# A change to a kernel

A Trainium2 kernel in raw Bass. Each change is traced through the code before it is run; then its result is given, and at the end why.

## The inputs

From the reference program:

~~~python
D_MODEL = 2048
BATCH = 1
SEQ = 256
DEPTH = 1
DEC_BATCH = 1
DEC_SEQ = 64
PAST_LEN = 128
CHUNK = 64
Q_BLOCK = 128
D_FF = 5632
SSM_WIDTH = D_MODEL // 2
SSM_GROUP = 16
SSM_GROUPS = SSM_WIDTH // SSM_GROUP
SSM_STATE = 64
MLA_HEADS = 16
QK_NOPE = 128
QK_ROPE = 64
V_DIM = 128
Q_LORA = 768
KV_LORA = 512
ROPE_THETA = 10000.0
MEM_TOKENS = 256
MEM_HEADS = 4
MEM_HEAD_DIM = 128
MEM_WIDTH = MEM_HEADS * MEM_HEAD_DIM
N_BRANCHES = 3
IN_SPLITS = (SSM_WIDTH,
             SSM_WIDTH + Q_LORA,
             SSM_WIDTH + Q_LORA + KV_LORA,
             SSM_WIDTH + Q_LORA + KV_LORA + QK_ROPE,
             SSM_WIDTH + Q_LORA + KV_LORA + QK_ROPE + MEM_WIDTH)
IN_COLS = IN_SPLITS[-1] + N_BRANCHES * D_MODEL
RMS_EPS = 1e-6
NEG_INF = -1e30
MLA_SCALE = (QK_NOPE + QK_ROPE) ** -0.5
MEM_SCALE = MEM_HEAD_DIM ** -0.5
kernel_name = "chunk_causal_s5_mla_memory_hybrid_step"
~~~

The reference program's inputs, by name, type and shape:

~~~text
x_prompt: float32 [1, 256, 2048]
x_sample: float32 [1, 64, 2048]
cache_kv_latent: float32 [1, 1, 128, 512]
cache_k_rope: float32 [1, 1, 128, 64]
cache_mem_k: float32 [1, 1, 256, 4, 128]
cache_mem_v: float32 [1, 1, 256, 4, 128]
state_ssm_re: float32 [1, 1, 64, 64]
state_ssm_im: float32 [1, 1, 64, 64]
mem_prompt: float32 [1, 256, 2048]
ffn1_norm: float32 [1, 2048]
ffn1_w_gate: float32 [1, 2048, 5632]
ffn1_w_up: float32 [1, 2048, 5632]
ffn1_w_down: float32 [1, 5632, 2048]
mix_norm: float32 [1, 2048]
w_in: float32 [1, 2048, 9024]
q_norm: float32 [1, 768]
w_uq: float32 [1, 768, 3072]
kv_norm: float32 [1, 512]
w_uk: float32 [1, 512, 2048]
w_uv: float32 [1, 512, 2048]
ssm_a_re: float32 [1, 64, 64]
ssm_a_im: float32 [1, 64, 64]
ssm_log_dt: float32 [1, 64]
ssm_b_re: float32 [1, 64, 64, 16]
ssm_b_im: float32 [1, 64, 64, 16]
ssm_c_re: float32 [1, 64, 16, 64]
ssm_c_im: float32 [1, 64, 16, 64]
ssm_d: float32 [1, 64, 16]
ssm_w_glu: float32 [1, 1024, 1024]
ssm_b_glu: float32 [1, 1024]
mem_norm: float32 [1, 2048]
w_mem_k: float32 [1, 2048, 512]
w_mem_v: float32 [1, 2048, 512]
w_br_ssm: float32 [1, 1024, 2048]
w_br_mla: float32 [1, 2048, 2048]
w_br_mem: float32 [1, 512, 2048]
w_out: float32 [1, 2048, 2048]
ffn2_norm: float32 [1, 2048]
ffn2_w_gate: float32 [1, 2048, 5632]
ffn2_w_up: float32 [1, 2048, 5632]
ffn2_w_down: float32 [1, 5632, 2048]
final_norm: float32 [2048]
~~~

## The kernel

This version passes the check below. Parts that the changes do not touch are left out, as marked.

~~~python
from contextlib import ExitStack, contextmanager
import numpy as np
import concourse.bass as bass
from concourse import mybir
F32 = mybir.dt.float32
F32R = mybir.dt.float32r
ACT = mybir.ActivationFunctionType
ALU = mybir.AluOpType
AX_X = mybir.AxisListType.X
P = 128
D = 2048
KD = D // P
N_P, N_S = 256, 64
N = N_P + N_S
# ... lines 15 to 20 left out
NOPE, HEADS, MEM_HEADS, HD = 128, 16, 4, 128
# ... lines 22 to 27 left out
MLA_SCALE = (NOPE + ROPE) ** -0.5
# ... lines 29 to 40 left out
C_ID, C_PERM, C_COS, C_SIN, C_HALF, C_MASK = 0, 128, 256, 576, 896, 1024
C_COLS = 1280
S_ARE, S_AIM, S_LDT, S_H0RE, S_H0IM = range(5)
(V_ZRE, V_LRE, V_ZIM, V_LIM, V_NZRE, V_NLRE, V_L2RE, V_L2IM, V_R4, V_C1, V_S1, V_R, V_DT, V_AR, V_PH, V_PS, V_PC,
 V_K, V_INV, V_T, V_NR) = range(21)
FFN_CH = 24 * FFN_BLOCKS
CH_MEM = 0
CH_FFN1 = CH_MEM + 16
CH_Z = CH_FFN1 + FFN_CH
Z_CHUNKS = 46
CH_MLA = CH_Z + Z_CHUNKS
CH_GLU = CH_MLA + 4 * 12
CH_MERGE = CH_GLU + 8
CH_FFN2 = CH_MERGE + 4 * 48
CH_END = CH_FFN2 + FFN_CH
TD_FFN1, TD_MERGE, TD_FFN2 = 0, 3 * FFN_BLOCKS, 3 * FFN_BLOCKS + 3 * 4
GR_MEM = (0, 0)
GR_FFN1 = (1, 1)
GR_Z = (1 + 33, 1 + 33)
GR_MLA = (GR_Z[0] + 8, GR_Z[1] + 1)
PD_MLA = 2
GR_GLU = (GR_MLA[0] + 32, GR_MLA[1])
GR_MERGE = (GR_GLU[0] + 4, GR_GLU[1])
GR_FFN2 = (GR_MERGE[0] + 20, GR_MERGE[1] + 20)
GR_END = (GR_FFN2[0] + 33, GR_FFN2[1] + 33)
SQ = {"ffn1": 0, "mix": 8, "q": 16, "kv": 19, "ffn2": 21, "fin": 29}
SA = {"ffn1": 0, "mix": 7, "q": 14, "kv": 16, "ffn2": 17, "fin": 24}
PAIRS = {"ffn1": 8, "mix": 8, "q": 3, "kv": 2, "ffn2": 8, "fin": 8}
AP = {"mem": 0, "ffn1": 8, "mix": 16, "q": 24, "kv": 27, "mix2": 29, "ffn2": 37}
# ... lines 70 to 76 stand in the diff
    pcols=[0, 128, 384],
    turns=[(0, 0, 6, 0), (1, 0, 6, 128), (1, 128, 6, 256), (2, 0, 7, 0), (2, 128, 7, 128)],
    turned=384, pv_bank=7,
    pv=[(0, 0, 256, 0, True, False), (1, 256, 128, 128, False, True),
        (2, 384, 64, 256, True, False), (3, 448, 64, 256, False, True)],
    scale=MLA_SCALE)
MEM_ATT = dict(
    tiles=[(0, 0, 128, 0, 256, 4, 0), (128, 0, 128, 0, 256, 4, 256), (192, 64, 64, 256, 256, 5, 0)],
    pcols=[0, 256, 512],
    turns=[(0, 0, 6, 0), (1, 0, 6, 128), (0, 128, 6, 256), (1, 128, 6, 384), (2, 0, 7, 0), (2, 128, 7, 128)],
    turned=512,
    pv=[(0, 0, 256, 0, True, False), (1, 256, 256, 0, False, True),
        (2, 512, 64, 256, True, False), (3, 576, 64, 256, False, True)],
    pv_bank=7, scale=MEM_SCALE)
def build(nc, t_in, t_out):
    with ExitStack() as ctx:
        def psum(name, shape):
            return ctx.enter_context(nc.psum_tensor(name, shape, F32))
        def sem(name):
            return ctx.enter_context(nc.semaphore(name))
        BASE = 16512
        END = nc.sbuf_usable_end
        class Region:
            def __init__(self, at):
                self.at = at
            def take(self, name, cols, dt=F32):
                shape = [P] + (list(cols) if isinstance(cols, (list, tuple)) else [cols])
                size = 4
                for c in shape[1:]:
                    size *= c
                t = nc.alloc_sbuf_tensor_at(name, shape, dt, offset=self.at)
                self.at += (size + 31) // 32 * 32
                assert self.at <= END, (name, self.at, END)
                return t
        R = Region(BASE)
        const = R.take("const", C_COLS)
# ... lines 113 to 120 left out
        rstd = R.take("rstd", N)
        rstd_mix = R.take("rstd_mix", N)
        mean = R.take("mean", N)
# ... lines 124 to 153 left out
        mkT = V.take("mkT", [MEM_HEADS, 512])
# ... lines 155 to 165 left out
        qmT = Z.take("qmT", [MEM_HEADS, N])
# ... lines 167 to 191 left out
        op = ops[0]
        S = Region(at)
        s_t2 = Region(v0 + 71680 - 1312).take("s_t2", [S_IT, BLKS])
        elh = S.take("elh", [2, 2, S_TILES, 8])
        sw = S.take("sw", [8, S_IT, 16])
        pq = S.take("pq", [2, T_BLK, 2, S_IT, 16])
        bp = S.take("bp", [2, S_IT, T_BLK, 32])
        uph = S.take("uph", [6, 2, S_TILES])
        e_t = S.take("e_t", [2, S_TILES, 4])
        assert S.at <= v0 + 71680 - 1312
        scratch = nc.dram_tensor("s5_operators", (S_STEPS, P, OP_COLS), F32, kind="Internal").ap()
        T = Region(v0 + 71680)
        mhi = T.take("mhi", [4, N], F32R)
        mlo = T.take("mlo", [4, N], F32R)
        L = Region(h0)
        cqhi = L.take("cqhi", [6, N], F32R)
        lathi = L.take("lathi", [4, 512], F32R)
        kr = L.take("kr", [2, KEYS])
        qrope = L.take("qrope", [4, N])
        cqlo = L.take("cqlo", [6, N], F32R)
        latlo = L.take("latlo", [4, 512], F32R)
        over_at = lambda a: CH_MLA - 8 + (a - 1) % 20480 // 2560 + 1
        CQHI_FREE = [over_at(2560 * (p + 1)) for p in range(3)]
        LATHI_FREE = over_at(7680 + 8192)
        CQLO_FREE = over_at(24576 + 7680)
        LATLO_FREE = over_at(32256 + 8192)
        assert L.at <= v0
# ... lines 219 to 224 stand in the diff
        assert K1.at <= v0 + 40960
        ymla = Region(v0).take("ymla", [HEADS, N])
        K2 = Region(v0 + 40960)
        vv = K2.take("vv", [4, WIN])
        mla_pT = K2.take("mla_pT", 512)
        mla_p = [mla_p0, K2.take("mla_p1", 640)]
        past = K2.take("past", [4, PAST])
        latf = K2.take("latf", [4, N])
        assert K2.at <= v0 + 61440
        rstd_kv = Region(v0 + 51200).take("rstd_kv", N)
        U = Region(v0 + 20480)
        yshi = U.take("yshi", [8, N], F32R)
        yslo = U.take("yslo", [8, N], F32R)
        gyhi = Region(v0 + 71680).take("gyhi", [8, N], F32R)
        gylo = Region(n0).take("gylo", [8, N], F32R)
        sgl = Region(v0 + 20480).take("sgl", [8, N])
        yalo = Region(v0).take("yalo", [HEADS, N], F32R)
        y = Region(v0).take("y", [8, 2, N])
        yahi = Region(v0 + 40960).take("yahi", [HEADS, N], F32R)
        banks = psum("banks", [P, 8, 512])
        fin_rs = banks[:, 1, 0:N]
        mem_acc = banks[:, 7].rearrange("p (h n) -> p h n", h=2)
        const_in = sem("const_in")
        gains_in = sem("gains_in")
        x_in = [sem(f"x_in{q}") for q in range(4)]
        s5p_in = sem("s5p_in")
        mem_in = [sem(f"mem_in{q}") for q in range(5)]
# ... lines 252 to 263 left out
        half_free = [sem("half0_free"), sem("half1_free")]
# ... lines 265 to 268 left out
        mem_sq = sem("mem_sq")
        mem_added = sem("mem_added")
        mem_squared = sem("mem_squared")
        mean_ready = sem("mean_ready")
        rstd_ready = sem("rstd_ready")
        hf_ready = sem("hf_ready")
        hf_hi = sem("hf_hi")
        hf_lo = sem("hf_lo")
        silu_ready = sem("silu_ready")
        silu_scaled = sem("silu_scaled")
        gate_ready = sem("gate_ready")
        z_scaled = sem("z_scaled")
        prod_set = sem("prod_set")
        tile_done = sem("tile_done")
        merged_set = sem("merged_set")
        prod_hi = sem("prod_hi")
        prod_lo = sem("prod_lo")
        past_hi = sem("past_hi")
        past_lo = sem("past_lo")
        lat_out = sem("lat_out")
        y_out = sem("y_out")
        x_last = sem("x_last")
        last_squares = sem("last_squares")
        fin_folded = sem("fin_folded")
        fin_root = sem("fin_root")
        fin_rstd = sem("fin_rstd")
        fin_copied = sem("fin_copied")
        y_gained = sem("y_gained")
# ... lines 297 to 303 stand in the diff
        exp_ready = sem("exp_ready")
        p_ready = sem("p_ready")
        p_turned = sem("p_turned")
        pT_ready = sem("pT_ready")
        pv_done = sem("pv_done")
        pv_out = sem("pv_out")
        ym_split = sem("ym_split")
        dve_link = sem("dve_link")
        s5_exp = sem("s5_exp")
        s5_arg = sem("s5_arg")
        s5_sin = sem("s5_sin")
        pads_set = sem("pads_set")
        pq_ready = sem("pq_ready")
        b_padded = sem("b_padded")
        q_padded = sem("q_padded")
        s5_turned = sem("s5_turned")
        own_ready = sem("own_ready")
        tz_set = sem("tz_set")
        op_ready = sem("op_ready")
        op_stored = sem("op_stored")
        states_set = sem("states_set")
        bu_ready = sem("bu_ready")
        s5_x = sem("s5_x")
        s5_y = sem("s5_y")
        gelu_ready = sem("gelu_ready")
        u_ready = sem("u_ready")
        u_ordered = sem("u_ordered")
        gy_hi = sem("gy_hi")
# ... lines 332 to 337 left out
        def wait(e, s, base, i=None, per=0):
            e.wait_ge(s, base if i is None else i * per + base)
        def over(a, n):
            return a[:].rearrange("p (o n) -> p o n", o=1).broadcast_to([P, n, N])
        def rows(w, r0, n, c0, width):
            return w[bass.ds(r0, n * P), bass.ds(c0, width)].rearrange("(t p) c -> p t c", p=P)
# ... lines 344 to 348 left out
        def round_w(e, c, size, i=None, per=0):
# ... lines 350 to 353 left out
            e.activation(whi[:, c % SPL, 0:size], raw[:, slot, 0:size], ACT.Copy).then_inc(w_hi, 1)
# ... lines 355 to 438 left out
        def ffn_stream(e, c0, visit, loop=None, between=None):
            for j, (kind, k) in enumerate(ffn_order(True, False)):
                visit(c0 + j, kind, k, 0, None, 0, "head", 0)
            loops = ((1, "body", 0), (S_STEPS, "prep", 1), (FFN_BLOCKS - 2 - S_STEPS, "body", S_STEPS + 1)) if (
                c0 == CH_FFN1) else ((FFN_BLOCKS - 1, "body", 0),)
            for trips, step, o in loops:
                with (loop(step, trips) if loop else e.Fori(0, trips)) as i:
                    for j, (kind, k) in enumerate(ffn_order(False, False)):
                        visit(c0 + 16 + 24 * o + j, kind, k, i, i, 24, step, o)
                if between is not None and o == 0:
                    between()
            ce = c0 + 16 + 24 * (FFN_BLOCKS - 1)
# ... lines 451 to 503 left out
        MLA_ORDER = ([("uq", un, k, n) for un in range(2) for k, n in ((0, 2), (2, 2), (4, 1), (5, 1))]
# ... lines 505 to 508 left out
        with nc.Block() as block:
            @block.sync
            def _(e):
# ... lines 512 to 525 left out
                def ffn_loads(c0, name):
                    def visit(c, kind, k, b, i, per, step, o):
# ... lines 528 to 551 left out
                        if c == CH_FFN1 + 15:
                            e.dma_start(const[:], t_in["const"]).then_inc(const_in, 16)
# ... lines 554 to 556 left out
                    ffn_stream(e, c0, visit)
# ... lines 558 to 588 left out
                def mla_load(j, i=None):
                    kind, un, k, n = MLA_ORDER[j]
                    width = QW if kind == "uq" else WIN
                    if i is None:
                        c, c_at = CH_MLA + j, un * QW if kind == "uq" else 0
                    else:
                        c = CH_MLA + 12 + j
                        c_at = e.snap(i * 2 * QW + (2 + un) * QW) if kind == "uq" else e.snap(i * WIN + WIN)
# ... lines 597 to 599 left out
                e.wait_ge(w_used, CH_MLA)
# ... lines 601 to 643 left out
            def _(e):
# ... lines 645 to 651 left out
                def scale_h(name, src, g, first, last, cols=N):
                    for p in range(first, last):
                        for t in (2 * p, 2 * p + 1):
                            ins = e.activation(hhi[:, t, 0:cols], src[:, t, 0:cols], ACT.Copy, scale=gains[:, g + t:g + t + 1])
                        ins.then_inc(hf_hi, 1)
                def next_h(name, g, c0, groups, first_half):
                    for w in range(4):
# ... lines 659 to 662 left out
                        if w < 3:
                            round_w(e, c0 + w, 2 * WIN)
                def root(name, out, cols=N):
                    e.wait_ge(mean_ready, 2 * NORM[name] + 2)
                    e.activation(out[:, 0:cols], mean[:, 0:cols], ACT.Sqrt).then_inc(rstd_ready, 1)
# ... lines 668 to 685 left out
                for c in range(12, 20):
                    k = c - 12
                    if k == 6:
                        e.wait_ge(mean_ready, 2)
                        e.activation(rcol[:], rcol[:], ACT.Sqrt)
                        root("mem", rstd, 256)
# ... lines 692 to 696 left out
                def operators(kind, k, i):
                    if (kind, k) == ("down", 2):
                        wait(e, pq_ready, 1, i, 1)
                        wait(e, own_ready, 1, i, 1)
                        for g in range(2):
                            r = slice(64 * g, 64 * g + 64)
                            for j in range(T_BLK):
                                ins = e.activation(bp[r, :, :, j, 16 * g:16 * g + 16], pq[r, :, T_BLK - 1 - j, 0], ACT.Copy)
                        ins.then_inc(b_padded, 1)
                        wait(e, op_stored, 32, i, 32)
                        for g in range(2):
                            r = slice(64 * g, 64 * g + 64)
                            for z in range(2):
                                ins = e.activation(op.qp[r, z, :, :, 16 * g:16 * g + 16].rearrange("p i j h -> p j i h"),
                                                   pq[r, z, :, 1], ACT.Copy)
                        ins.then_inc(q_padded, 1)
                    if (kind, k) == ("up", 4):
                        wait(e, s5_turned, 1, i, 1)
                        for z in range(2):
                            e.activation(op.pT[:, z], banks[:, z, :].rearrange("p (i m) -> p i m", i=S_IT), ACT.Copy)
                        wait(e, own_ready, 2, i, 1)
                        own = banks[:, 2, 0:128].rearrange("p (i h) -> p i h", i=S_IT)
                        for a in range(T_BLK):
                            for j in range(a, T_BLK):
                                r = 32 * (T_BLK - 1 - (j - a))
                                ins = e.activation(op.tz[32 * a:32 * a + 32, :, 32 * j:32 * j + 32], own[r:r + 32], ACT.Copy)
# ... lines 723 to 728 left out
                def ffn(name, c0, gr, g):
                    if name == "ffn2":
                        next_h(name, g, c0, gr, 0)
# ... lines 732 to 736 left out
                    def visit(c, kind, k, b, i, per, step, o):
                        if step == "head" and kind == "up" and k == 3:
                            root(name, rstd)
                        if c >= c0 + (4 if name == "ffn1" else 3):
# ... lines 741 to 754 left out
                    ffn_stream(e, c0, visit)
                ffn("ffn1", CH_FFN1, GR_FFN1, G_FFN1)
                next_h("mix", G_MIX, CH_Z, GR_Z, 0)
                def gelu(s):
                    e.wait_ge(s5_x, s + 1)
                    own = slice(S_IT * s, S_IT * s + S_IT)
                    for k, last in enumerate((B_P, BLKS)):
                        for z in range(2):
                            ins = e.activation(states[:, 2 * k + z, own].rearrange("p (i o) -> p i o", o=1),
                                               xs[s % 2][:, z, :, last:last + 1], ACT.Copy)
# ... lines 765 to 770 left out
                def drain(w):
# ... lines 772 to 774 left out
                    e.activation(z_out[w - 2], src, ACT.Copy).then_inc(half_free[0], 1)
                for n in range(Z_CHUNKS):
# ... lines 777 to 786 left out
                    if n == Z_CHUNKS - 5:
                        root("q", rstd)
                    if n == Z_CHUNKS - 4:
                        e.wait_ge(half_free[0], GR_MLA[0] - 2)
                        squares("kv", ckvT, 0, 2)
                    if n == Z_CHUNKS - 2:
                        for p in range(3):
                            e.wait_ge(hf_ready, HR["q"] + p + 1)
                            e.wait_ge(w_used, CQHI_FREE[p])
                            e.activation(cqhi[:, 2 * p:2 * p + 2], cqT[:, 2 * p:2 * p + 2], ACT.Copy).then_inc(hf_hi, 1)
# ... lines 797 to 799 left out
                def softmax(att, p_sb, h, i=None):
                    wait(e, max_ready, h + 1, i, 4)
                    for t, (q0, r0, nq, k0, nk, bank, col) in enumerate(att["tiles"]):
                        r = slice(r0, r0 + nq)
                        ins = e.activation(p_sb[r, att["pcols"][t]:att["pcols"][t] + nk],
                                           banks[r, bank, col:col + nk], ACT.Exp, scale=att["scale"],
                                           bias=stats[r, 1, t:t + 1], accum_out=stats[r, 2, t:t + 1])
                    ins.then_inc(exp_ready, 1)
                def token_order(a, j):
                    dst = u[32 * a:32 * a + 32].rearrange("p m (c k) -> p m c k", k=T_BLK)
                    src = u4[32 * j:32 * j + 32, a:a + 29:S_IT, :]
                    e.activation(dst[:, :, 0:B_P, j], src[:, :, 0:B_P], ACT.Copy)
                    return e.activation(dst[:, :, B_P:B_P + B_S, j], src[:, :, B_P + 1:BLKS], ACT.Copy)
                e.wait_ge(gelu_ready, S_STEPS)
                token_order(2, 0)
                token_order(2, 1)
                root("kv", rstd_kv)
                round_w(e, CH_MLA, size_of_mla(MLA_ORDER[0][0], MLA_ORDER[0][3]))
                token_order(2, 2)
                token_order(2, 3)
                round_w(e, CH_MLA + 1, size_of_mla(MLA_ORDER[1][0], MLA_ORDER[1][3]))
                token_order(3, 0)
                token_order(3, 1)
                round_w(e, CH_MLA + 2, size_of_mla(MLA_ORDER[2][0], MLA_ORDER[2][3]))
                e.wait_ge(w_used, LATHI_FREE)
                for p in range(2):
                    e.wait_ge(hf_ready, HR["kv"] + p + 1)
                    for q in range(2):
                        ins = e.activation(lathi[:, 2 * p + q, 0:N_P], latf[:, 2 * p + q, 0:N_P], ACT.Copy)
                        ins = e.activation(lathi[:, 2 * p + q, N_P + PAST:KEYS], latf[:, 2 * p + q, N_P:N], ACT.Copy)
                    ins.then_inc(hf_hi, 1)
                token_order(3, 2)
# ... lines 832 to 839 stand in the diff
                        if c0 + j >= CH_MLA + 3:
                            round_w(e, c0 + j, size_of_mla(kind, n), i, 12)
                        if att is MEM_ATT and j in (7, 8, 10, 11):
                            if j == 7:
                                e.wait_ge(u_ordered, 1)
# ... lines 845 to 850 stand in the diff
                def glu_gate(w):
                    for r in range(2):
                        if r == 0:
                            e.wait_ge(pair_done, PD_MLA + 16 + w + 1)
                        else:
                            e.wait_ge(w_used, CH_GLU + 4 * w + 4)
                        for m in (2 * r, 2 * r + 1):
                            t = 4 * w + m
                            ins = e.activation(sgl[:, t], banks[:, m, 0:N], ACT.Sigmoid,
                                               bias=gains[:, G_BGLU + t:G_BGLU + t + 1])
                        ins.then_inc(half_free[0], 1)
                for c in range(8):
                    if c in (4, 5, 6, 7):
                        softmax(MLA_ATT, mla_p[(c - 4) % 2], AT_MLA + 12 + c - 4)
                    if c == 7:
                        e.wait_ge(lat_out, 32)
                        glu_gate(0)
                    round_w(e, CH_GLU + c, 2 * WIN)
                    if c >= 4:
                        scale_h("mix2", x, G_MIX, 2 * c - 8, 2 * c - 6)
                for c in range(3):
                    round_w(e, CH_MERGE + c, 2 * WIN)
                glu_gate(1)
                def merge_act(c, item, i, step, g):
                    kind, b, k, half, before = item
                    n = BR[b][2] if kind == "branch" else 2
                    if c >= CH_MERGE + 3:
# ... lines 878 to 884 left out
                for w in range(3):
                    e.wait_ge(half_free[w % 2], GR_END[w % 2] - (1 if w < 2 else 0))
                    squares("fin", x, 2 * w, 2 * w + 2)
                    if w == 1:
                        for t in range(6):
                            ins = e.activation(y[:, t // 2, t % 2], x[:, t], ACT.Copy, scale=gains[:, G_FIN + t:G_FIN + t + 1])
# ... lines 891 to 895 left out
                e.activation(rstd[:], banks[:, 0, 0:N], ACT.Sqrt, scale=1.0 / D, bias=eps[:, 0:1]).then_inc(fin_root, 1)
                e.wait_ge(fin_rstd, 1)
                e.activation(fin_rs, rstd[:], ACT.Copy).then_inc(fin_copied, 1)
            @block.gpsimd
            def _(e):
# ... lines 901 to 909 left out
                def ffn_splits(c0, done):
                    def visit(c, kind, k, b, i, per, step, o):
                        if c >= c0 + done:
                            split_w(e, c, 2 * WIN, i, per)
                    ffn_stream(e, c0, visit)
# ... lines 915 to 932 left out
                for j in range(3):
                    split_w(e, CH_MLA + j, size_of_mla(MLA_ORDER[j][0], MLA_ORDER[j][3]))
# ... lines 935 to 948 left out
                for j in range(3, 12):
                    split_w(e, CH_MLA + j, size_of_mla(MLA_ORDER[j][0], MLA_ORDER[j][3]))
# ... lines 951 to 955 left out
                with e.Fori(0, 3) as i:
                    for j, (kind, un, k, n) in enumerate(MLA_ORDER):
                        split_w(e, CH_MLA + 12 + j, size_of_mla(kind, n), i, 12)
# ... lines 959 to 965 left out
                for p in range(3):
                    e.tensor_tensor(y[:, p], y[:, p], over(rstd, 2), ALU.mult).then_inc(y_pool, 1)
            @block.tensor
            def _(e):
# ... lines 970 to 985 left out
                def window(half, c0, ahi, alo, tiles, width, kpairs, cols=N, norm=None):
                    for k in range(kpairs):
                        if norm is not None:
                            e.wait_ge(hf_lo, AP[norm] + k + 1)
                        products(e, c0 + k, half, 2, width, tiles, ahi, alo, 2 * k, k == 0, k == kpairs - 1, cols)
# ... lines 991 to 996 left out
                def operators(i, gr):
# ... lines 998 to 1000 left out
                    for z in range(2):
                        for t in range(S_IT):
                            ins = e.transpose(banks[:, z, t * P:(t + 1) * P], bp[:, z, t].rearrange("p k h -> p (k h)"),
                                              const[:, C_ID:C_ID + P])
# ... lines 1005 to 1011 left out
                def ffn(name, c0, gr):
# ... lines 1013 to 1056 left out
                    ffn_stream(e, c0, visit)
# ... lines 1058 to 1083 left out
                for w, (c_at, width, half) in enumerate(Z_WIN):
                    nt, nk = z_tiles[w], Z_AT[w + 1] - Z_AT[w]
                    for k in range(nk):
# ... lines 1087 to 1093 left out
                        if n_at == Z_CHUNKS - 9:
                            sums("q", 6)
                            e.wait_ge(z_scaled, 2)
                            e.matmul(banks[:, 7, 0:N], const[:, C_PERM:C_PERM + P], krraw[:], start=True,
# ... lines 1098 to 1110 left out
                        if w >= 5:
                            pair_products(e, CH_Z + n_at, 2, width, 4, hhi, hlo, 2 * k, k == 0, k == 7,
                                          (lambda: e.wait_ge(half_free[0], GR_MLA[0] - 2)) if w == 6 else None)
# ... lines 1114 to 1117 left out
                def score(att, h0_, h, keys, queries, extra, i=None):
                    if h0_ + h >= 1:
                        wait(e, exp_ready, h0_ + h, i, 4)
# ... lines 1121 to 1126 left out
                def turn(att, h0_, h, p_sb, i=None):
                    wait(e, p_ready, h0_ + h + 1, i, 4)
                    if att is MEM_ATT:
# ... lines 1130 to 1135 left out
                    for t, kk, bank, col in att["turns"]:
                        at = att["pcols"][t] + kk
                        ins = e.transpose(banks[:, bank, col:col + P], p_sb[h % 2][:, at:at + P], const[:, C_ID:C_ID + P])
# ... lines 1139 to 1147 left out
                e.wait_ge(half_free[0], GR_MLA[0] - 1)
                e.wait_ge(half_free[1], GR_MLA[1])
                e.wait_ge(gelu_ready, S_STEPS)
                e.wait_ge(memkv_in, 32)
                def extra(h, q0, k0, nk):
                    return [(qrope[:, h, q0:q0 + P], kr[:, h % 2, k0:k0 + nk])]
                def attend(part, h, base, i=None):
                    done = GR_MLA[0] + 2 * (base - AT_MLA)
                    if part == "S":
                        if h == 0:
                            wait(e, half_free[0], done + 6, i, 8)
                            wait(e, q_rotated, (base - AT_MLA) // 2 + 2, i, 2)
                        score(MLA_ATT, base, h, kn, qn, extra, i)
                    elif part == "T":
                        turn(MLA_ATT, base, h, mla_p, i)
                    else:
                        if h == 0:
                            wait(e, half_free[0], done + 8, i, 8)
                        weigh(MLA_ATT, base, h, vv, mla_pT, i)
                def remember(part, h):
                    if part == "S":
                        score(MEM_ATT, AT_MEM, h, mkT, qmT, lambda h, q0, k0, nk: [])
                    elif part == "T":
                        turn(MEM_ATT, AT_MEM, h, mem_p)
                    else:
                        weigh(MEM_ATT, AT_MEM, h, mv, mem_pT)
                def mla_pass(first, i=None):
                    beside = {0: ["S0"], 2: ["S1"], 3: ["T0"], 4: ["V0"], 5: ["S2"], 6: ["T1"], 7: ["S3", "V1"],
                              8: ["T2"], 9: ["V2"], 10: ["T3"], 11: ["V3"]}
                    n_pass = 0 if first else 1
                    for j, (kind, un, k, n) in enumerate(MLA_ORDER):
                        c = CH_MLA + 12 * n_pass + j
                        for part in beside.get(j, []):
                            if first:
# ... lines 1182 to 1192 stand in the diff
                            wait(e, half_free[0], done - 1, i, 8)
                        if first and kind == "uq":
                            e.wait_ge(hf_lo, AP["q"] + k // 2 + 1)
                        if first and kind == "uk" and k == 0:
                            e.wait_ge(hf_lo, AP["kv"] + 2)
                            e.wait_ge(past_lo, 2)
                        free = lambda: wait(e, half_free[0], done, i, 8)
                        if kind == "uq":
                            pair_products(e, c, n, QW, 3, cqhi, cqlo, k, k == 0, k == 5, free, N, i, 12)
                        elif kind == "uk":
                            pair_products(e, c, n, WIN, 4, lathi, latlo, k, k == 0, k == 2, free, KEYS, i, 12)
                        else:
                            pair_token_products(e, c, n, 4, lathi, latlo, k, k == 0, k == 2, free, i, 12)
                mla_pass(True)
                e.wait_ge(kr_rotated, 2)
                e.wait_ge(kr_in, 32)
                with e.Fori(0, 3) as i:
                    mla_pass(False, i)
                e.wait_ge(gy_lo, 4)
                beside = [["S0"], ["S1", "T0"], ["V0", "S2", "T1"], ["V1", "S3", "T2"], ["V2"], ["T3"], ["V3"], []]
                for c in range(8):
                    for part in beside[c]:
                        attend(part[0], int(part[1]), AT_MLA + 12)
                    done = GR_GLU[0] + 2 * (c // 4)
                    if c % 4 == 0:
                        e.wait_ge(half_free[0], done - 1)
                    pair_products(e, CH_GLU + c, 2, WIN, 4, gyhi, gylo, 2 * (c % 4), c % 4 == 0, c % 4 == 3,
                                  lambda: e.wait_ge(half_free[0], done))
                e.wait_ge(pv_out, AT_MLA + 16)
# ... lines 1222 to 1256 left out
            def _(e):
# ... lines 1258 to 1271 left out
                def mean_inv(name, dim, cols=N, bank=0):
                    e.wait_ge(sq_summed, NORM[name] + 1)
                    e.tensor_scalar(mean[:, 0:cols], banks[:, bank, 0:cols], 1.0 / dim, EPS, ALU.mult,
                                    ALU.add).then_inc(mean_ready, 1)
                    e.wait_ge(mean_ready, 2 * NORM[name] + 1)
                    e.reciprocal(mean[:, 0:cols], mean[:, 0:cols]).then_inc(mean_ready, 1)
# ... lines 1278 to 1296 left out
                def add_squares(name, first, last):
                    a = square_at(name, 0)
                    for p in range(max(first, 1), last):
# ... lines 1300 to 1302 left out
                        e.tensor_tensor(a, a, square_at(name, p), ALU.add).then_inc(sq_added, 1)
# ... lines 1304 to 1306 left out
                def tt(out, a, b, op):
                    link(e.tensor_tensor(out, a, b, op))
# ... lines 1309 to 1329 left out
                def phase(quarter, out):
                    ts(v[V_K], v[V_PH], 1 / two_pi, ALU.mult, quarter, ALU.add)
                    ts(v[V_K], v[V_K], 12582912.0, ALU.add)
                    ts(v[V_K], v[V_K], 12582912.0, ALU.subtract)
                    src = v[V_PH]
                    for c in (c1, c2, c3):
                        link(e.scalar_tensor_tensor(out=out, in0=v[V_K], scalar=-c, in1=src, op0=ALU.mult, op1=ALU.add))
                        src = out
                    ts(out, out, two_pi * quarter, ALU.add)
# ... lines 1339 to 1343 left out
                tt(v[V_PH], aim, v[V_DT], ALU.mult)
                phase(0.0, v[V_PS])
                for p in range(1, 8):
# ... lines 1347 to 1349 left out
                    e.tensor_tensor(mem_acc if p < 7 else sqs[3][:, :, 0:256], mem_acc, sqs[(p - 1) % 3][:, :, 0:256],
                                    ALU.add).then_inc(mem_added if p < 7 else mem_squared, 1)
                split_h("ffn1", x, G_FFN1, 0, 1)
                e.wait_ge(sq_summed, 1)
                link(e.tensor_scalar(rcol[:], banks[:, 6, 320:324], 1.0 / D, EPS, ALU.mult, ALU.add))
# ... lines 1355 to 1359 left out
                rs = rstd[:, 0:256].rearrange("p (o n) -> p o n", o=1).broadcast_to([P, 4, 256])
# ... lines 1361 to 1369 left out
                def square(c2, s2, c, s, t):
                    tt(c2, c, c, ALU.mult)
                    tt(t, s, s, ALU.mult)
                    tt(s2, c, s, ALU.mult)
                    tt(c2, c2, t, ALU.subtract)
                    ts(s2, s2, 2.0, ALU.mult)
                def s5_constants():
                    e.wait_ge(s5_sin, 2)
                    tt(v[V_LRE], v[V_R], v[V_C1], ALU.mult)
                    tt(v[V_LIM], v[V_R], v[V_S1], ALU.mult)
                    tt(v[V_INV], are, are, ALU.mult)
                    tt(v[V_T], aim, aim, ALU.mult)
                    tt(v[V_INV], v[V_INV], v[V_T], ALU.add)
                    link(e.reciprocal(v[V_INV], v[V_INV]))
                    ts(v[V_NR], v[V_LRE], 1.0, ALU.subtract)
                    for out, a, b, op in ((V_ZRE, (v[V_NR], are), (v[V_LIM], aim), ALU.add),
                                          (V_ZIM, (v[V_LIM], are), (v[V_NR], aim), ALU.subtract)):
                        tt(v[out], a[0], a[1], ALU.mult)
                        tt(v[V_T], b[0], b[1], ALU.mult)
                        tt(v[out], v[out], v[V_T], op)
                        tt(v[out], v[out], v[V_INV], ALU.mult)
# ... lines 1391 to 1394 left out
                    tt(v[V_T], v[V_R], v[V_R], ALU.mult)
                    tt(v[V_R4], v[V_T], v[V_T], ALU.mult)
# ... lines 1397 to 1401 left out
                def s5_turn_tables():
                    e.memset(elh[:, :, 0, :, 0:1], 1.0)
                    link(e.memset(elh[:, :, 1, :, 0:1], 0.0))
                    for k in range(3):
                        n = 1 << k
                        for h in range(2):
# ... lines 1408 to 1410 left out
                            tt(ec[:, :, n:2 * n], ec[:, :, 0:n], uc, ALU.mult)
                            tt(e_t[:, 0, :, 0:n], es[:, :, 0:n], us, ALU.mult)
                            tt(es[:, :, n:2 * n], ec[:, :, 0:n], us, ALU.mult)
                            tt(e_t[:, 1, :, 0:n], es[:, :, 0:n], uc, ALU.mult)
                            tt(ec[:, :, n:2 * n], ec[:, :, n:2 * n], e_t[:, 0, :, 0:n], ALU.subtract)
                            tt(es[:, :, n:2 * n], es[:, :, n:2 * n], e_t[:, 1, :, 0:n], ALU.add)
                grow = lambda a, n: a.rearrange("p (i o) -> p i o", o=1).broadcast_to([P, S_IT, n])
                def powers(i):
# ... lines 1419 to 1440 left out
                    link(four((flat(0, 1, 2), flat(1, 1, 2)), flat(0, 0, 1), flat(1, 0, 1), factor(V_LRE, 0, 2),
                              factor(V_LIM, 0, 2), factor(V_LRE, 0, 2), (ALU.add, ALU.subtract)))
                    four((flat(0, 2, 4), flat(1, 2, 4)), flat(0, 0, 2), flat(1, 0, 2), factor(V_L2RE, 0, 4),
                         factor(V_L2IM, 0, 4), factor(V_L2RE, 0, 4), (ALU.add, ALU.subtract)).then_inc(pq_ready, 1)
                    wait(e, pq_ready, 1, i, 1)
                def phases(i):
# ... lines 1447 to 1463 left out
                    link(e.tensor_tensor(ee[:, 1, :, 0:B_P], ee[:, 1, :, 0:B_P], s_t2[:, :, 0:B_P], ALU.add))
# ... lines 1465 to 1467 left out
                    ident = const[:, C_ID:C_ID + P].rearrange("p (o m) -> p o m", o=1).broadcast_to([P, S_IT, P])
                    d = gains[:, bass.ds(e.snap(i * S_IT + G_D), S_IT)].rearrange("p (i o) -> p i o", o=1).broadcast_to([P, S_IT, P])
                    tt(dtz[:], ident, d, ALU.mult)
                    wait(e, tz_set, 1, i, 1)
                    e.tensor_tensor(tz, tz, dtz[:], ALU.add).then_inc(op_ready, 1)
                    wait(e, op_ready, 1, i, 1)
                def add_down(half, w, scale, i=None, per=0):
                    for m in range(4):
                        ins = e.scalar_tensor_tensor(out=x[:, 4 * w + m], in0=banks[:, 4 * half + m, 0:N], scalar=scale,
                                                     in1=x[:, 4 * w + m], op0=ALU.mult, op1=ALU.add)
                    ins.then_inc(half_free[half], 1)
                def add_last(c):
# ... lines 1480 to 1482 left out
                    e.tensor_tensor(acc[:, 0], acc[:, 0], acc[:, 1], ALU.add).then_inc(fin_folded, 1)
                    for m in range(4):
# ... lines 1485 to 1488 left out
                        e.scalar_tensor_tensor(out=x[:, 12 + m], in0=banks[:, 4 + m, 0:N], scalar=0.5, in1=x[:, 12 + m],
                                               op0=ALU.mult, op1=ALU.add).then_inc(x_last, 1)
                        if m in (1, 2):
                            e.wait_ge(last_squares, m)
                            e.wait_ge(fin_folded, m)
                            e.tensor_tensor(acc[:, 0], acc[:, 0], last_sq(m - 1), ALU.add).then_inc(fin_folded, 1)
                def ffn(name, c0, gr, g):
# ... lines 1496 to 1499 left out
                    def visit(c, kind, k, b, i, per, step, o):
                        gr, base = (gr0[0] + 3 * o, gr0[1] + 3 * o), base0 + o
# ... lines 1502 to 1506 left out
                        if step != "tail" and kind == ("down" if body else "up") and k == 0:
# ... lines 1508 to 1510 left out
                            for m in range(4):
                                ins = e.tensor_tensor(silu_g[:, m], banks[:, m, 0:N], rstd[:], ALU.mult)
# ... lines 1513 to 1515 left out
                        if kind == "up" and k == 7:
                            wait(e, silu_ready, base + (2 if body else 1), i, 1)
                            e.tensor_tensor(silu_g[:], silu_g[:], over(rstd, 4), ALU.mult).then_inc(silu_scaled, 1)
                            wait(e, silu_scaled, base + (2 if body else 1), i, 1)
                            done = (TD_FFN1 if name == "ffn1" else TD_FFN2) + 3 * o + (3 if body else 0)
                            at = base + (1 if body else 0)
# ... lines 1522 to 1552 left out
                    ffn_stream(e, c0, visit, lambda step, trips: loop(trips, PREP_LINKS if step == "prep" else 0),
# ... lines 1554 to 1556 left out
                def recurrence(s):
# ... lines 1558 to 1572 left out
                    link(e.tensor_tensor(b_im, b_im, s_t2[:], ALU.add))
                    e.tensor_tensor(b_re[:, :, gap], b_re[:, :, gap], g1(s5p[:, S_H0RE, own]), ALU.add)
                    link(e.tensor_tensor(b_im[:, :, gap], b_im[:, :, gap], g1(s5p[:, S_H0IM, own]), ALU.add))
                    e.tensor_tensor_scan(flat_re, dec, flat_re, 0.0, ALU.mult, ALU.add)
                    link(e.tensor_tensor_scan(flat_im, dec, flat_im, 0.0, ALU.mult, ALU.add))
# ... lines 1578 to 1585 left out
                    e.tensor_tensor(x_re, x_re, b_re, ALU.add)
# ... lines 1587 to 1607 left out
                def biggest(att, h0_, h, i=None):
# ... lines 1609 to 1613 left out
                    e.tensor_scalar(stats[:, 1, 0:3], stats[:, 0, 0:3], -att["scale"], None,
                                    ALU.mult).then_inc(max_ready, 1)
                def normalise(att, h0_, h, p_sb, i=None):
                    wait(e, exp_ready, h0_ + h + 1, i, 4)
# ... lines 1618 to 1666 left out
                drain_pairs(ckvT, PD_MLA - 1, CH_MLA - 8)
                e.wait_ge(rstd_ready, NORM["q"] + 1)
                for t in range(6):
                    ins = e.scalar_tensor_tensor(out=cqT[:, t], in0=cqT[:, t], scalar=gains[:, G_Q + t:G_Q + t + 1],
                                                 in1=rstd[:], op0=ALU.mult, op1=ALU.mult)
                    if t % 2:
                        ins.then_inc(hf_ready, 1)
                cos, sin = const[:, C_COS:C_COS + N], const[:, C_SIN:C_SIN + N]
                e.wait_ge(kr_turned, 1)
                tt(mean[:], banks[:, 7, 0:N], sin, ALU.mult)
                tt(krraw[:], krraw[:], cos, ALU.mult)
                e.tensor_tensor(krraw[:], krraw[:], mean[:], ALU.add).then_inc(kr_rotated, 1)
# ... lines 1679 to 1696 left out
                drain_pairs(qmT, PD_MLA, CH_MLA)
                def mask_rows():
                    for z in range(2):
                        spare = slice(64 - 64 * z, 128 - 64 * z)
                        e.memset(kr[spare, z, :], 0.0)
                        link(e.memset(qrope[spare, z:4:2, :], 0.0))
                        for row, chunk in ((spare.start, 0), (spare.start + 32, 2)):
                            at = 64 * chunk
                            e.memset(qrope[row:row + 1, z:4:2, at:at + 64], 1.0)
                            ins = e.memset(kr[row:row + 1, z, at + 64:at + 128], -1e30)
                        link(ins)
                def take_kr():
                    for z in range(2):
                        r = slice(64 * z, 64 * z + 64)
                        e.tensor_copy(kr[r, z, 0:N_P], krraw[r, 0:N_P])
                        ins = e.tensor_copy(kr[r, z, N_P + PAST:KEYS], krraw[r, N_P:N])
                    ins.then_inc(kr_rotated, 1)
                def take_window(group, base, i=None):
                    wait(e, pair_done, PD_MLA + 4 * base + group + 1, i, 4)
                    if group < 2:
                        ins = e.tensor_copy(qn[:, 2 * group:2 * group + 2, :], banks[:, 0:2, 0:N])
                    elif group == 2:
                        ins = e.tensor_copy(kn[:, 0:2], banks[:, 0:2, 0:KEYS])
                    else:
                        ins = e.tensor_copy(vv[:, 0:2], banks[:, 0:2, :])
                    ins.then_inc(half_free[0], 1)
                    wait(e, w_used, CH_MLA + 12 * base + (4, 8, 10, 12)[group], i, 12)
                    if group < 2:
                        ins = e.tensor_copy(qraw[:, group], banks[:, 2, 0:N])
                    elif group == 2:
                        ins = e.tensor_copy(kn[:, 2:4], banks[:, 2:4, 0:KEYS])
                    else:
# ... lines 1729 to 1742 stand in the diff
                    biggest(att, A, 1, i)
                    take_turned(att, A, 0, pT, i)
                    take_window(0, base, i)
                    take_out(att, A, 0, out(0), i)
                    normalise(att, A, 1, p_sb, i)
                    between(0)
                    biggest(att, A, 2, i)
                    take_turned(att, A, 1, pT, i)
                    normalise(att, A, 2, p_sb, i)
                    biggest(att, A, 3, i)
                    take_out(att, A, 1, out(1), i)
                    take_window(1, base, i)
                    take_turned(att, A, 2, pT, i)
                    normalise(att, A, 3, p_sb, i)
                    between(1)
                    between(2)
                    take_out(att, A, 2, out(2), i)
                    take_window(2, base, i)
                    take_turned(att, A, 3, pT, i)
                    rotate(0, base, i)
                    rotate(1, base, i)
                    between(3)
                    take_out(att, A, 3, out(3), i)
                    after()
                    take_window(3, base, i)
                def beside_memory(a):
                    if a == 0:
# ... lines 1770 to 1774 left out
                def after_memory():
                    e.wait_ge(pv_out, MEM_HEADS)
# ... lines 1777 to 1786 left out
                with loop(3, MLA_LINKS) as i:
                    at = e.snap(i * 4)
                    attention_pass(MLA_ATT, AT_MLA, mla_p, mla_pT, lambda h: ymla[:, bass.ds(at + h, 1), :], 1, i)
                heads(MLA_ATT, AT_MLA + 12, mla_p, mla_pT, lambda h: ymla[:, 12 + h, :])
                e.wait_ge(pv_out, AT_MLA + 16)
                split_h("mix2", x, G_MIX, 2, 8)
                e.wait_ge(w_used, CH_GLU + 8)
                tt(u[:], gyhi[:].bitcast(F32), gylo[:].bitcast(F32), ALU.add)
                e.wait_ge(half_free[0], GR_GLU[0] + 4)
                tt(u[:], u[:], sgl[:], ALU.mult)
# ... lines 1797 to 1803 left out
                def merge_dve(c, item, i, step, g):
# ... lines 1805 to 1810 left out
                    if kind == "branch" and k == BR[b][1] - 1 and b < 2:
# ... lines 1812 to 1816 left out
                        if b:
                            link(ins)
                            ins = e.tensor_tensor(merged[:], merged[:], banks[:, 4:8, 0:N], ALU.add)
                        ins.then_inc(half_free[1], 1)
                        wait(e, half_free[1], g[1] + before + 1, i, 5)
                    if kind == "branch" and k == BR[b][1] - 1 and b == 2:
# ... lines 1823 to 1825 left out
                        for m in range(4):
# ... lines 1827 to 1833 left out
                            e.tensor_tensor(o, o, merged[:, m], ALU.add).then_inc(merged_set, 1)
# ... lines 1835 to 1847 left out
                merge_stream(e, merge_dve, lambda: loop(3, MERGE_LINKS))
# ... lines 1849 to 1851 left out
                e.reciprocal(rstd[:], rstd[:]).then_inc(fin_rstd, 1)
                e.wait_ge(fin_rstd, 1)
                for p in range(3, 8):
                    for q in range(2):
# ... lines 1856 to 1858 left out
                        ins = e.scalar_tensor_tensor(out=y[:, p, q], in0=x[:, t], scalar=gains[:, G_FIN + t:G_FIN + t + 1],
                                                     in1=rstd[:] if t == 6 else fin_rs, op0=ALU.mult, op1=ALU.mult)
# ... lines 1861 to 1863 left out
def _constants():
    c = np.zeros((P, C_COLS), np.float32)
    c[:, C_ID:C_ID + P] = np.eye(P, dtype=np.float32)
    for b in (0, 64):
        for r in range(32):
            c[b + 32 + r, C_PERM + b + r] = -1.0
            c[b + r, C_PERM + b + 32 + r] = 1.0
# ... lines 1871 to 1875 left out
    c[:, C_SIN:C_SIN + N] = np.tile(np.sin(ang), (4, 1))
# ... lines 1877 to 1879 left out
def kernel(**inp):
# ... lines 1881 to 1905 left out
    arrays = {
        "const": _constants(), "gains": gains, "s5p": s5p,
# ... lines 1908 to 1933 left out
    mk = np.asarray(r["o_mkT"]).T.reshape(1, 1, 256, MEM_HEADS, HD)
    mv = np.asarray(r["o_mv"]).reshape(1, 1, 256, MEM_HEADS, HD)
    return tuple(np.ascontiguousarray(v) for v in (
        y_p, y_s, l_p[None], k_p[None], mk, mv, st[0], st[1], l_s[None], k_s[None], st[2], st[3]))
~~~

## The check

Each version is built for the chip and then run in the instruction-level simulator with its race detector on. The run must end, and the outputs must be finite and agree with the reference within bounds. A version can fail by a data race, a semaphore race, a deadlock, NaN or inf, wrong values, a read of memory that it has not written, or a refusal by the build. The simulator fills memory that was never written with NaN and refuses most reads of bytes that still belong to an earlier tile.

## Change 1, to the kernel above

~~~diff
--- before.py
+++ after.py
@@ -70,7 +70,7 @@
 HR = {"q": 0, "kv": 3, "fin": 5}
 NORM = {"mem": 0, "ffn1": 1, "mix": 2, "q": 3, "kv": 4, "ffn2": 5, "fin": 6}
 PREP_LINKS = 9
-MLA_LINKS, MERGE_LINKS = 12, 5
+MLA_LINKS, MERGE_LINKS = 10, 5
 AT_MEM, AT_MLA = 0, MEM_HEADS
 MLA_ATT = dict(
     tiles=[(0, 0, 128, 0, 128, 4, 0), (128, 0, 128, 0, 256, 4, 128), (192, 64, 64, 256, 192, 5, 0)],
@@ -219,6 +219,7 @@
         K1 = Region(v0 + 20480)
         qn = K1.take("qn", [4, N])
         qraw = K1.take("qraw", [2, N])
+        qswap = [rstd, mean]
         K1 = Region(v16 + 14080)
         kn = K1.take("kn", [4, KEYS])
         mla_p0 = K1.take("mla_p0", 640)
@@ -297,7 +298,7 @@
         y_pool = sem("y_pool")
         kr_turned = sem("kr_turned")
         kr_rotated = sem("kr_rotated")
-        q_turned = sem("q_turned")
+        q_swapped = sem("q_swapped")
         q_rotated = sem("q_rotated")
         scores = sem("scores")
         max_ready = sem("max_ready")
@@ -832,8 +833,16 @@
                 token_order(3, 3).then_inc(u_ordered, 1)
                 e.wait_ge(past_in, 16)
                 e.activation(lathi[:, :, N_P:N_P + PAST], past[:], ACT.Copy).then_inc(past_hi, 1)
+                def swap_halves(un, c0, i):
+                    wait(e, half_free[0], GR_MLA[0] + 8 * ((c0 - CH_MLA) // 12) + 2 * un + 2, i, 8)
+                    for r in range(0, P, 32):
+                        ins = e.activation(qswap[un][r:r + 32], qraw[r ^ 32:(r ^ 32) + 32, un], ACT.Copy,
+                                           scale=1.0 if r & 32 else -1.0)
+                    ins.then_inc(q_swapped, 1)
                 def mla_rounds(att, p_sb, base, c0, i=None):
                     for j, (kind, un, k, n) in enumerate(MLA_ORDER):
+                        if j == 8:
+                            swap_halves(0, c0, i)
                         if j in (4, 6, 9, 11):
                             h = (4, 6, 9, 11).index(j)
                             softmax(att, p_sb[h % 2], base + h, i)
@@ -845,6 +854,7 @@
                                 e.wait_ge(u_ready, 1)
                             t = slice(2 * (7, 8, 10, 11).index(j), 2 * (7, 8, 10, 11).index(j) + 2)
                             e.activation(gyhi[:, t], u[:, t], ACT.Copy).then_inc(gy_hi, 1)
+                    swap_halves(1, c0, i)
                 mla_rounds(MEM_ATT, mem_p, AT_MEM, CH_MLA)
                 with e.Fori(0, 3) as i:
                     mla_rounds(MLA_ATT, mla_p, AT_MLA, CH_MLA + 12, i)
@@ -1182,11 +1192,6 @@
                                 remember(part[0], int(part[1]))
                             else:
                                 attend(part[0], int(part[1]), AT_MLA, i)
-                        if j == 10:
-                            wait(e, exp_ready, AT_MLA + 4 if i is not None else MEM_HEADS, i, 4)
-                            for r in range(2):
-                                e.matmul(banks[:, 5 - r, 0:N], const[:, C_PERM:C_PERM + P], qraw[:, r], start=True,
-                                         stop=True).then_inc(q_turned, 1)
                         group = un if kind == "uq" else 2 if kind == "uk" else 3
                         done = GR_MLA[0] + 8 * n_pass + 2 * group
                         if k == 0:
@@ -1729,14 +1734,12 @@
                         ins = e.tensor_copy(vv[:, 2:4], banks[:, 2:4, :])
                     ins.then_inc(half_free[0], 1)
                 def rotate(un, base, i=None):
-                    wait(e, q_turned, 2 * base + un + 1, i, 2)
-                    tt(mean[:], banks[:, 5 - un, 0:N], sin, ALU.mult)
+                    wait(e, q_swapped, 2 * base + un + 1, i, 2)
+                    e.tensor_tensor(qswap[un][:], qswap[un][:], sin, ALU.mult)
                     tt(qraw[:, un], qraw[:, un], cos, ALU.mult)
-                    e.tensor_tensor(qrope[0:64, 2 * un], qraw[0:64, un], mean[0:64], ALU.add)
-                    e.tensor_tensor(qrope[64:128, 2 * un + 1], qraw[64:128, un], mean[64:128],
+                    e.tensor_tensor(qrope[0:64, 2 * un], qraw[0:64, un], qswap[un][0:64], ALU.add)
+                    e.tensor_tensor(qrope[64:128, 2 * un + 1], qraw[64:128, un], qswap[un][64:128],
                                     ALU.add).then_inc(q_rotated, 1)
-                    if un == 0:
-                        wait(e, q_rotated, 2 * base + 1, i, 2)
                 def attention_pass(att, A, p_sb, pT, out, base, i=None, between=lambda a: None, after=lambda: None):
                     biggest(att, A, 0, i)
                     normalise(att, A, 0, p_sb, i)
~~~

### Trace

1. The diff, hunk by hunk.
 - `MLA_LINKS` goes 12 to 10: the per-trip count of `dve_link` increments for the MLA loop.
 - `qswap = [rstd, mean]`: two existing [128, 320] F32 SBUF buffers get a second name.
 - Semaphore `q_turned` is replaced by `q_swapped`.
 - ACT gains `swap_halves(un, c0, i)`: it waits on `half_free[0]`, reads `qraw`, writes `rstd` or `mean`, increments `q_swapped`. It is called at j == 8 and after the j loop.
 - PE loses the j == 10 block: an `exp_ready` wait and two permutation matmuls into banks 5 and 4.
 - DVE `rotate` waits on `q_swapped`, multiplies `qswap[un]` in place, adds from it, and loses the `q_rotated` wait for un == 0.

2. Link count. The old `rotate` had two `tt` calls, each a `link`; the new one has a single `tt`. Two rotates per pass give 4 links before and 2 after. 12 - 2 = 10, which matches. The memory pass is not in the loop and its links are counted as they are issued.

3. Is the swap the same permutation? `c[b + 32 + r, C_PERM + b + r] = -1.0` makes out[b+r] = -in[b+32+r]; the other line makes out[b+32+r] = +in[b+r].
 - r = 0: writes 0:32 from 32:64, `r & 32` is 0, scale -1.
 - r = 32: writes 32:64 from 0:32, scale 1.
 - r = 64: from 96:128, scale -1. r = 96: from 64:96, scale 1.
 All four agree. ACT computes func(scale * in + bias), and Copy with -1.0 or 1.0 is exact.

4. Legality of the ACT operands. Source and destination start in different 32-partition quadrants. `operators` already does an activation with `op.tz[32 * a:...]` from `own[r:r + 32]`, and `token_order` moves between `u4[32 * j...]` and `u[32 * a...]`. Shapes are [32, 320] on both sides: `qraw` is [P, 2, N] indexed by `un`. It is SBUF to SBUF, F32.

5. Semaphore values. `take_window` gives two increments of `half_free[0]` per group, the second after `qraw[:, group]` is copied. Four groups give 8 per pass.
 - Pass 0, un 0: the wait is GR_MLA[0] + 0 + 0 + 2, reached by the second increment of group 0. Un 1: +4, the second of group 1.
 - Loop i = 0: c0 = CH_MLA + 12, so 8 + 2 = 10 and 12. Middle i = 1: 18 and 20. Last i = 2: 26 and 28.
 PE's `done = GR_MLA[0] + 8 * n_pass + 2 * group` uses the same numbering. At group 0 it waits for exactly GR_MLA[0], so every earlier Z increment is already in, ACT's `drain` among them. In this phase the printed incrementer is DVE alone; ACT's `glu_gate` comes later. No foreign increment meets the wait.

6. `q_swapped`. Pass 0 gives 1 and 2; `rotate` with base 0 waits for 1 and 2. In the loop, base = 1 with 2 per trip waits for 3, 4, then 5, 6, then 7, 8. Four passes produce 8. `q_rotated` still gets two per pass, so PE's last wait at base AT_MLA + 12, 6 + 2 = 8, is met.

7. Can ACT block for ever at j == 8? It holds chunk 8 until `take_window(0)` ends. Before that DVE needs S1 (PE j = 2, needing exp 1 from ACT's softmax at j = 4), T0 (PE j = 3), `take_window(0)`'s `pair_done`, and `w_used` of chunk 3. ACT has issued softmax at 4 and 6 and rounded chunks through 7 by then. PE needs nothing from chunk 8 to finish chunk 3. No cycle.
 The memory pass adds `wait_ge(u_ready, 1)` at j = 7. That wait precedes the new one in ACT order, and `take_window(0)` precedes `between(0)`, so the new wait does not depend on later ACT work there.

8. Can it block after the loop? `swap_halves(1)` needs `take_window(1)`. DVE first does `biggest(3)`, needing S3 at PE j = 7, which needs exp 3 from ACT's softmax at j = 9; then `take_out(1)` needs V1 at PE j = 7. ACT has passed j = 11 and rounded all 12 chunks. `between(1)` comes after. `rotate(0)` waits for the j == 8 swap and `rotate(1)` for this one. Next-pass chunks are rounded later, but PE cannot need them before finishing this pass. It progresses.

9. Is `rstd` or `mean` still live? `rstd` last received the q norm; DVE's `cqT` scaling reads it before `take_window(0)` in DVE order. The kv norm uses `rstd_kv`, the mixer keeps `rstd_mix`. `mean` is read by ACT in `root("kv", rstd_kv)`, ahead of the swaps on ACT's queue, and by DVE in the `krraw` rotation, ahead of `take_window(1)`. ffn2 recomputes both: `root` waits for `mean_ready`, which follows the rotates on DVE. The left-out lines of `beside_memory` cannot be inspected; the printed ones show no other reader.

10. Reuse across passes. Could ACT overwrite `qswap[0]` while DVE reads it from the last pass? ACT waits for the next pass's second group-0 increment, issued after both old rotates. VectorE is strict FIFO with a start held until the pipe drains, so the old reads have ended. Could DVE rewrite `qraw` under ACT's read? Its `cos` multiply and the next `take_window` both follow the `q_swapped` wait. `sgl` shares bytes with `qraw`, but ACT writes it itself later, after `pair_done` from PE, which had waited for `q_rotated`.

11. New DVE neighbours. The in-place `qswap * sin` has no link, and the adds read it. The Trainium skill's VectorE page warns that a same-engine read after write goes stale with no semaphore, and that a semaphore or one intervening DVE op removes it. Here the linked `tt(qraw, cos)` sits between and is waited for, and it retires after the earlier multiply. `recurrence` has the same shape: unlinked `b_re` add, linked `b_im` add, then a scan over `b_re`. `qraw[64:128]` and `qswap[64:128]` start in one quadrant.

12. Removed `q_rotated` wait at un == 0. It stopped rotate 1 from overwriting the single `mean`. The two halves now use different buffers, different `qraw` rows and different `qrope` slices, so nothing is left for it to order.

13. Removed PE block. Its `exp_ready` wait guarded banks 5 and 4 against the matmuls now gone. The next S0 waits for `exp_ready` itself in `score`. Did `q_turned` also keep `qrope` from being rewritten while PE scored the previous heads? S3 is at j = 7, and DVE runs `biggest(3)` and `normalise(3)`, whose `exp_ready` wait of h + 1 = 4 implies S3 is complete, before `rotate(0)`. That closes it.

14. Weighing. No fault survives. The riskiest new access is ACT's write of `rstd` and `mean` as scratch while DVE used them recently; it is closed by the `half_free[0]` wait at GR_MLA[0] + 8 * pass + 2 * un + 2 together with DVE's order. The remaining uncertainty is a hidden reader of those two buffers. The forecast is that the version passes.

Verdict before the run: it passes the check (chance of passing: 88 in 100).

### Result

The version passed the check. It also gave the right result on a Trainium2 chip.

## Why change 1 passed

A near version read memory that it had not written, or went out of bounds:

~~~text
RuntimeError: Attempt to read data for sbuf tensor krraw_82 (id: 39) accessed memory that's potentially conflicting with
  - qswap_113 (line 107, 
~~~

From that version to this one:

~~~diff
--- before.py
+++ after.py
@@ -220,5 +220,5 @@
         qn = K1.take("qn", [4, N])
         qraw = K1.take("qraw", [2, N])
-        qswap = [K1.take("qswap", N), mean]
+        qswap = [rstd, mean]
         K1 = Region(v16 + 14080)
         kn = K1.take("kn", [4, KEYS])
~~~

The riskiest choice is where the swapped halves live. ACT now writes a full [128, 320] F32 buffer per `un` while DVE is still in the attention passes, so each buffer must have no other live user. `qswap = [rstd, mean]` reuses two buffers whose printed readers are done: `rstd` is last read by the `cqT` scaling, `mean` by `root("kv", rstd_kv)` earlier on ACT's queue and by the `krraw` rotation earlier on DVE's. ACT's wait on `half_free[0]` at `GR_MLA[0] + 8 * ((c0 - CH_MLA) // 12) + 2 * un + 2` follows those DVE reads.

The near version differs in one line, `qswap = [K1.take("qswap", N), mean]`, which takes 1280 new bytes behind `qraw` in the region at `v0 + 20480`. Its message reports a read of `krraw` over bytes that potentially conflict with `qswap`. So that extra slot lay over `krraw`, which `take_kr` still reads. The placement of `krraw` and the call of `take_kr` are not printed, and the message does not name the reading instruction. The PE matmul on `krraw[:]` and `tt(krraw[:], krraw[:], cos, ALU.mult)` both come before `take_window(0)`, for which the first write of `qswap` waits, so the read is likely the one in `take_kr` or one in a left-out line. Using `rstd` adds no bytes to the region, so the overlap does not arise.

The trace in hindsight. The forecast was right. Step 9 decided it, by listing the printed readers of `rstd` and `mean`; it left the unprinted `beside_memory` lines open, and the simulator result settles that doubt for the checker. The trace did not discuss what new space behind `qraw` would have hit, which the near run shows. Step 10's "issued after both old rotates" holds for the reuse across passes that it treats; pass 0 has no earlier rotate, and there the cover is the one of step 9, DVE's earlier reads of `rstd` and `mean`. Its reason "with a start held until the pipe drains" is too broad, since the Trainium skill's VectorE page says that an instruction that is not held starts earlier. The firm cover is printed: PE's S0 of the next pass waits for `q_rotated`, PE's products follow it, and `take_window(0)` waits for their `pair_done`. Step 10's "`sgl` shares bytes with `qraw`" holds: both regions start at `v0 + 20480`, `qn` taking 5120 bytes and `sgl` 10240. Steps 7 and 8 rested partly on left-out `between` bodies.

To carry over. When a change gives scratch data a home in a hand-placed SBUF layout, check every tensor over those bytes and its last read against the first new write, whether the home is a new slot or a reused buffer.
